# A change to a kernel

A Trainium2 kernel in raw Bass. Each change is traced through the code before it is run; then its result is given, and at the end why.

## The inputs

From the reference program:

~~~python
D_MODEL = 1024
BATCH = 1
SEQ = 1024
DEPTH = 1
DEC_BATCH = 8
DEC_SEQ = 8
PAST_LEN = 2048
PAGE_SIZE = 128
D_ATTN = D_MODEL // 2
D_CONV = D_MODEL - D_ATTN
HEAD_DIM = 64
N_HEADS = D_ATTN // HEAD_DIM
N_KV_HEADS = 2
KV_DIM = N_KV_HEADS * HEAD_DIM
WINDOW = 128
BLOCK = 128
CONV_WIDTH = 31
CONV_GROUPS = 8
MEM_LEN = 256
MEM_HEADS = 4
MEM_HEAD_DIM = D_MODEL // MEM_HEADS
N_GROUPS = 4
EXPERTS_PER_GROUP = 8
N_EXPERTS = N_GROUPS * EXPERTS_PER_GROUP
TOP_K = 2
D_EXPERT = D_MODEL // 4
D_IN = D_ATTN + 2 * KV_DIM + 2 * D_CONV
EPS = 1e-6
NEG_INF = -1e30
kernel_name = 'hymba_swa_conformer_hmoe_step'
~~~

The reference program's inputs, by name, type and shape:

~~~text
x_prompt: float32 [1, 1024, 1024]
x_sample: float32 [8, 8, 1024]
cache_swa_k: float32 [1, 8, 128, 2, 64]
cache_swa_v: float32 [1, 8, 128, 2, 64]
state_conv: float32 [1, 8, 30, 512]
cache_mem_k: float32 [1, 8, 256, 4, 256]
cache_mem_v: float32 [1, 8, 256, 4, 256]
mem_prompt: float32 [1, 256, 1024]
norm_mix_g: float32 [1, 1024]
w_in: float32 [1, 1024, 1792]
q_norm_g: float32 [1, 64]
k_norm_g: float32 [1, 64]
attn_sinks: float32 [1, 8]
conv_dw_w: float32 [1, 31, 512]
conv_dw_b: float32 [1, 512]
conv_ln_g: float32 [1, 512]
conv_ln_b: float32 [1, 512]
w_out: float32 [1, 1024, 1024]
norm_xa_g: float32 [1, 1024]
norm_mem_g: float32 [1, 1024]
w_mq: float32 [1, 1024, 1024]
w_mk: float32 [1, 1024, 1024]
w_mv: float32 [1, 1024, 1024]
mq_norm_g: float32 [1, 256]
mk_norm_g: float32 [1, 256]
w_mo: float32 [1, 1024, 1024]
norm_ffn_g: float32 [1, 1024]
w_router_group: float32 [1, 1024, 4]
b_router_group: float32 [1, 4]
w_router_expert: float32 [1, 1024, 32]
b_router_expert: float32 [1, 32]
w_exp_gate: float32 [1, 32, 1024, 256]
w_exp_up: float32 [1, 32, 1024, 256]
w_exp_down: float32 [1, 32, 256, 1024]
~~~

## The kernel

This version passes the check below. Parts that the changes do not touch are left out, as marked.

~~~python
import numpy as np
import concourse.bass as bass
from concourse import mybir
from contextlib import ExitStack
D = 1024
DC = D // 128
SEQ, DEC_B, DEC_T = 1024, 8, 8
NS = DEC_B * DEC_T
NTOK = SEQ + NS
HEADS, HD, KVH = 8, 64, 2
CONV, TAPS = 512, 31
CC = CONV // 128
PAST = TAPS - 1
DIN = 512 + 2 * 128 + 2 * CONV
MEM, MH, MHD = 256, 4, 256
# ... lines 16 to 36 stand in the diff
    CAT[_n] = (_at, _at + _w)
    _at += _w
NCONST = _at
def shape_constants():
    c = np.zeros((128, NCONST), np.float32)
    p = np.arange(128)
    def put(name, v):
        c[:v.shape[0], CAT[name][0]:CAT[name][1]] = v
# ... lines 45 to 52 left out
    rows = []
    for kv in range(KVH):
        slope = 2.0 ** -(4.0 * kv + j + 1)
        for g in range(2):
            same = (4 * g + b4)[:, None] == (t // DEC_T)[None, :]
            dist = np.concatenate([np.where(dc < 128, dc, MASKED), np.where(same & (dn >= 0), dn, MASKED)], 1)
            rows.append(-slope[:, None] / SCALE * dist)
# ... lines 60 to 101 stand in the diff
    def place(w, u):
        slot[w] = u
        count[u] += 1
        landed[w] = count[u]
# ... lines 106 to 115 left out
NEED, USES, WSLOT, LANDED, FREED, LOADS = weight_plan()
def build(nc, i, o):
    f32 = mybir.dt.float32
    i32 = mybir.dt.int32
    ALU = mybir.AluOpType
    ACT = mybir.ActivationFunctionType
    X = mybir.AxisListType.X
    ctx = ExitStack()
    with ctx:
        def sb(name, cols, dt=f32, rows=128):
            return ctx.enter_context(nc.sbuf_tensor(name, [rows, cols], dt))
        def sem(name):
            return ctx.enter_context(nc.semaphore(name))
        W = sb("W", 38912)
        RIN, ROUT, RMQ, RMO = 0, 14336, 22528, 30720
        G = sb("G", 12800)
        cst = sb("cst", 256)
        ident, meanw = cst[:, 0:128], cst[:, 128:256]
# ... lines 134 to 140 left out
        LG = sb("LG", NT * 36)
        WR = sb("WR", DC * 36)
        gate_1 = sb("gate_1", 1)
        idxs = sb("idxs", 4, i32)
# ... lines 145 to 150 stand in the diff
            n = int(np.prod(dims))
            v = base[:, off:off + n]
            if len(dims) == 2:
                return v.rearrange("p (a b) -> p a b", a=dims[0])
            if len(dims) == 3:
                return v.rearrange("p (a b c) -> p a b c", a=dims[0], b=dims[1])
            if len(dims) == 4:
                return v.rearrange("p (a b c d) -> p a b c d", a=dims[0], b=dims[1], c=dims[2])
            return v
# ... lines 160 to 179 left out
        S = view(W, RMO, HEADS, 256)
# ... lines 181 to 218 left out
        S2S = view(W, ROUT, 2, MEM)
# ... lines 220 to 230 stand in the diff
            v = view(W, _t[0], *dims)
# ... lines 232 to 240 stand in the diff
            v = view(G, _r[0], *dims)
# ... lines 242 to 250 stand in the diff
        SLOT = [(0, 4096), (6144, 10240), (RMQ, RMQ + 4096), (RMO, RMO + 4096)]
# ... lines 252 to 255 left out
        ZG = [view(W, ROUT + 1024 * r, D) for r in range(2)]
# ... lines 257 to 261 left out
        B = [ctx.enter_context(nc.psum_tensor(f"bank{k}", [128, 512], f32)) for k in range(8)]
# ... lines 263 to 279 left out
        M = {n: sem(n) for n in """c_in memg_in small_in bc_in win_in wout_in wmq_in wmo_in dist_in wr_in skv_in rconst_in
            moved_out vec_tdone vec_ready mhalf_ready mean_eps
            x_sq x_rs x_rt z_ready zt_done ht_ready
            mk_done mv_done mk_sq mk_ssq mk_rs mk_normed mkn_ready mv_ready mkt_done mktA_ready mktD_ready mem_out
            pq_done pub_done qn_ready kn_ready v_ready kvu_out
            ub_sig u_ready qT_done uT_done kT_done qT_ready uT_ready kT_ready
# ... lines 286 to 293 left out
        AFTER, ALIAS = {}, {}
        for name, (first, count) in {
# ... lines 296 to 344 left out
            "r_rows": ("mkn_ready", 2),
# ... lines 346 to 351 stand in the diff
        for name, first in ALIAS.items():
# ... lines 353 to 359 left out
        wgu_in, zg_in, added = ring("wgu_in", SLOTS), ring("zg_in", 2), ring("added", YBUFS)
# ... lines 361 to 364 left out
        def wait_add(eng, n):
            eng.wait_ge(added[n % YBUFS], adds_upto(n))
        ADDS0 = adds_upto((NB - 1) // YBUFS * YBUFS)
        def bc(ap, n, axis):
            if axis == 2:
                return ap[:, :, None].to_broadcast([ap.shape[0], ap.shape[1], n])
            return ap[:, None, :].to_broadcast([ap.shape[0], n, ap.shape[1]])
# ... lines 372 to 378 left out
        def load_gate_up(eng, e, u):
            eng.dma_start(WGU[u][:, 0], expert_rows("w_exp_gate", e, DC)).then_inc(wgu_in[u], 16)
            eng.dma_start(WGU[u][:, 1], expert_rows("w_exp_up", e, DC)).then_inc(wgu_in[u], 16)
        def load_down(eng, e, u):
            eng.dma_start(WD[u], expert_rows("w_exp_down", e, 2)).then_inc(wdn_in[u], 16)
# ... lines 384 to 398 left out
        def _(sp):
# ... lines 400 to 445 left out
            for it in range(NT + 2):
# ... lines 447 to 458 left out
                if s1 == 0:
# ... lines 460 to 462 left out
                    for b in range(DEC_B):
                        rows = slice(b * DEC_T, (b + 1) * DEC_T)
                        sp.dma_start(o["swa_k_s"][0, b, 128 - DEC_T:128].rearrange("t h d -> t (h d)"), KN[rows, :]).then_inc(M["kvu_out"], 16)
                        sp.dma_start(o["swa_v_s"][0, b, 128 - DEC_T:128].rearrange("t h d -> t (h d)"), VV[0][rows, :]).then_inc(M["kvu_out"], 16)
                        sp.dma_start(o["conv_s"][0, b, PAST - DEC_T:PAST], U[rows, :]).then_inc(M["kvu_out"], 16)
# ... lines 468 to 483 left out
                if 5 <= s3 <= 7:
# ... lines 485 to 490 stand in the diff
                sp.dma_start(MKB[b % 2], i["cache_mem_k"][0, b].rearrange("(h p) e d -> p h (e d)", p=128)).then_inc(mk_in[b % 2], 16)
# ... lines 492 to 498 left out
            for it in range(NT + 2):
                s1, s2, s3 = it, it - 1, it - 2
                if it == 0:
                    sp.dma_start(RC, kc[:, CAT["tri"][0]:NCONST]).then_inc(M["rconst_in"], 16)
# ... lines 503 to 519 left out
                        sp.dma_start(MVB[b], i["cache_mem_v"][0, b].rearrange("(h p) e d -> p h (e d)", p=128)).then_inc(mv_in[b % 4], 16)
# ... lines 521 to 535 stand in the diff
                    for k in range(4):
# ... lines 537 to 553 stand in the diff
            for n in range(NB):
                if n + 1 < NB and FREED[n + 1]:
                    sp.wait_ge(M["gu_done"], n + 2)
                    for w in FREED[n + 1]:
                        load_gate_up(sp, expert_id(w), WSLOT[w])
# ... lines 559 to 568 stand in the diff
                    load_down(sp, e, 0)
# ... lines 570 to 573 left out
        def _(pool):
# ... lines 575 to 577 left out
            def rsqrt(src, dst, rs_sem, mul):
                pool.tensor_scalar(dst, src, mul, EPS, ALU.mult, ALU.add).then_inc(M["mean_eps"], 1)
# ... lines 580 to 582 left out
                pool.tensor_tensor(dst, dst, half, ALU.pow).then_inc(M[rs_sem], 1)
# ... lines 584 to 618 left out
            def gather(col, landed, buf):
                pool.indirect_dma_start(out=buf, out_offset=None, in_=z3_d,
                                        in_offset=bass.IndirectOffsetOnAxis(ap=col, axis=0),
                                        bounds_check=NTOK - 1, oob_is_err=False).then_inc(landed, 16)
            def add_rows(at_p, at_s, buf, landed):
                pool.indirect_dma_start(out=yp_flat, out_offset=bass.IndirectOffsetOnAxis(ap=at_p, axis=0), in_=buf, in_offset=None,
                                        bounds_check=SEQ - 1, oob_is_err=False, compute_op=ALU.add).then_inc(landed, 16)
# ... lines 626 to 649 stand in the diff
                    for k in range(4):
                        pool.wait_ge(x2_out[k], 16 * len(range(k, NT, 4)))
                if n >= 3:
# ... lines 653 to 666 stand in the diff
# ... lines 667 to 675 left out
        def _(pe):
            pe.wait_ge(M["c_in"], 16)
            pe.wait_ge(M["memg_in"], 16)
            pe.transpose(B[6][:, 0:8], STAGE[0:8, :], ident[0:8, 0:8]).then_inc(M["vec_tdone"], 1)
# ... lines 680 to 952 left out
            def turn_memory(b):
                pe.wait_ge(mk_in[b % 2], 16 * (b // 2 + 1))
                for mt in range(2):
                    for half, (got, done) in enumerate((("mkbA_ready", "mkb_tA"), ("mkbD_ready", "mkb_tD"))):
# ... lines 957 to 960 left out
                        bank = B[(4 if mt == 0 else 0) + half]
# ... lines 962 to 965 left out
            def route_rank(s4):
                n4 = rows_of(s4)
# ... lines 968 to 972 left out
            def route_table(s4):
                n4 = rows_of(s4)
                pe.wait_ge(M["r_rows"], AFTER["r_rows"] + s4 + 1)
# ... lines 976 to 988 stand in the diff
                s1, s2, s3, s4 = it, it - 1, it - 2, it - 3
                if s1 < NT:
# ... lines 991 to 994 left out
                    if s1 >= 3:
                        pe.wait_ge(M["h3_ready"], AFTER["h3_ready"] + 2 * (s1 - 2))
                        pe.wait_ge(M["lg_ready"], AFTER["lg_ready"] + s1 - 2)
# ... lines 998 to 1118 left out
                if 0 < s2 < NT:
# ... lines 1120 to 1130 stand in the diff
                    for c in range(4):
                        k = 4 * half + c
# ... lines 1133 to 1142 stand in the diff
                        mm = pe.matmul(B[2 + par][lo:hi, :], HG[par][:, c, lo:hi], WGU[u][:, :, c, :], start=(c == 0), stop=(c == DC - 1), skip_group_check=True)
# ... lines 1144 to 1154 left out
            def expert_step(n):
                p = n % 2
                if n + 1 < NB:
                    pe.wait_ge(M["hg_ready"], n * 2 + 4)
                    weights_of(n + 1, wgu_in, 32, [0] * SLOTS)
                    if n:
                        pe.wait_ge(M["ab_ready"], n)
                    gate_up(tiles_of(n + 1), 1 - p).then_inc(M["gu_done"], 1)
                pe.wait_ge(M["ab_ready"], n + 1)
                if n == OVER_AT + 1:
                    pe.wait_ge(M["over_ready"], 1)
                for c in range(2):
                    mm = pe.transpose(B[4 + p][:, c * 128:(c + 1) * 128], AB[p][:, c * 128:(c + 1) * 128], ident)
                mm.then_inc(M["at_done"], 1)
# ... lines 1169 to 1174 stand in the diff
                    for k in range(2 * NT):
# ... lines 1176 to 1183 left out
            pe.wait_ge(M["route_ready"], 1)
# ... lines 1185 to 1191 left out
            for n in range(NB):
# ... lines 1193 to 1201 stand in the diff
                    pe.wait_ge(wgu_in[0], n * 32 + 32 * LOADS[0])
                    gate_up([(0, 128, 0)], 0).then_inc(M["over_gu"], 1)
                    pe.wait_ge(M["ab_ready"], n + NB)
# ... lines 1205 to 1214 left out
        def _(act):
            act.wait_ge(M["vec_tdone"], 1)
            act.activation(cvec[:, 0:8], B[6][:, 0:8], ACT.Copy).then_inc(M["vec_ready"], 1)
            def sum_sq(n, rows, src, junk=JUNK):
                act.activation(junk[0:rows, :], src[0:rows, :], ACT.Square, accum_out=st[0:rows, n % 2:n % 2 + 1]).then_inc(M["x_sq"], 1)
# ... lines 1220 to 1476 left out
            def expert_step(n):
# ... lines 1478 to 1484 left out
                act.wait_ge(M["dn_done"], n * 2 + 1)
# ... lines 1486 to 1494 stand in the diff
                    act.activation(AT[0], B[4][:, 0:256].rearrange("p (c t) -> p c t", c=2), ACT.Copy).then_inc(M["over_atr"], 1)
# ... lines 1496 to 1499 left out
        def _(dve):
            steps = [0]
            def link(ins):
                steps[0] += 1
                ins.then_inc(M["dve"], 1)
                dve.wait_ge(M["dve"], steps[0])
# ... lines 1506 to 1578 left out
            for it in range(NT + 2):
# ... lines 1580 to 1724 left out
                if s2 == NT - 1:
                    dve.wait_ge(M["conv_tap"], CC * TAPS * s2 + CC * DVE_TAPS)
                    dve.wait_ge(M["fold_done"], 1)
                    dve.tensor_tensor(Y[s2], Y[s2], B[3][:, :].rearrange("p (c t) -> p c t", c=CC), ALU.add).then_inc(M["conv_tap"], CC * (TAPS - DVE_TAPS))
# ... lines 1729 to 1737 left out
            def route_hot(s3):
                n = rows_of(s3)
                lg, top, key, sel = LG[0:n, 36 * s3:36 * s3 + 36], T_TOP[0:n, :], T_KEY[0:n, :], T_SEL[0:n, :]
                og = T_OG[0:n, :]
                def first_max(oh, x, best, w):
# ... lines 1743 to 1745 left out
                    link(dve.tensor_scalar(oh, key[:, 0:w], top[:, 3:4], None, ALU.is_equal))
# ... lines 1747 to 1754 stand in the diff
                link(dve.tensor_scalar(lg[:, 0:NG], lg[:, 0:NG], top[:, 0:1], None, ALU.subtract))
# ... lines 1756 to 1764 left out
                dve.tensor_tensor(RM[0:n, :], RO[0:n, 0, :], RO[0:n, 1, :], ALU.add).then_inc(M["r_hot"], 1)
            def route_rows(s4):
                n = rows_of(s4)
                keep, gate = LG[0:n, 36 * s4 + 5:36 * s4 + 9], LG[0:n, 36 * s4 + 9:36 * s4 + 11]
                part = T_GATE[0:n, :]
# ... lines 1770 to 1774 left out
                dve.tensor_scalar(RR[0:n, 1, :], iota[0:n, :], keep[:, 1:2], None, ALU.is_equal).then_inc(M["r_rows"], 1)
# ... lines 1776 to 1780 left out
                dve.tensor_scalar(RQ[0:n, 1, 1, :], RO[0:n, 1, :], gate[:, 1:2], None, ALU.mult).then_inc(M["r_gates"], 1)
# ... lines 1782 to 1817 stand in the diff
            for it in range(1, NT + 3):
# ... lines 1819 to 1895 left out
                if s1 < NT:
# ... lines 1897 to 1899 left out
                    dve.tensor_reduce(st[0:n1, 32:36], Z[0:n1, :].rearrange("p (h d) -> p h d", h=MH), X, ALU.add).then_inc(M["q2_ssq"], 1)
# ... lines 1901 to 1906 left out
# ... lines 1907 to 1912 stand in the diff
                if 0 <= s3 < NT:
                    route_hot(s3)
                if 0 <= s2 < NT:
                    xr = XB(s2)
                    for half in range(2):
# ... lines 1918 to 1950 stand in the diff
                    a.then_inc(M["r_rows"], 1)
            def route_eids():
                link(dve.tensor_tensor(RE3, bc(o16, NE, 2), bc(RBASE[:, 1:33], OVER, 1), ALU.is_ge))
# ... lines 1954 to 1970 stand in the diff
                    got = B[5 - n % 2][:, 256:256 + 2 * OVER].rearrange("p (k e) -> p k e", k=2)
                    link(dve.tensor_scalar(R_TOK, got[:, 0, :], PAD_TOK, None, ALU.add))
                    dve.tensor_copy(idx_i[:, NR:NSLOT], R_TOK)
# ... lines 1974 to 1980 stand in the diff
# ... lines 1981 to 1984 left out
            def expert_step(n):
                p = n % 2
# ... lines 1987 to 1993 stand in the diff
# ... lines 1994 to 1999 left out
# ... lines 2000 to 2008 stand in the diff
                    activate(0, EB[0], AB[0], gate_1[:, 0:1]).then_inc(M["ab_ready"], 1)
# ... lines 2010 to 2037 left out
~~~

## The check

Each version is built for the chip and then run in the instruction-level simulator with its race detector on. The run must end, and the outputs must be finite and agree with the reference within bounds. A version can fail by a data race, a semaphore race, a deadlock, NaN or inf, wrong values, a read of memory that it has not written, or a refusal by the build. The simulator fills memory that was never written with NaN and refuses most reads of bytes that still belong to an earlier tile.

## Change 1, to the kernel above

~~~diff
--- before.py
+++ after.py
@@ -16,21 +16,37 @@
 NG, EPG = 4, 8
 NE, FE = 32, 256
 NT = 9
-WIDE, PART = 96, 32
-NR = NE * 3 // 4
-STATIC_OVER, OVER = 4, 22
+PART = 32
+NR = 24
+OVER = 28
 NSLOT = NR + OVER
-NB = NR + STATIC_OVER
+NB = NR
 EVEN = (NB + 1) // 2
+POS = 256
+SORT_TILE = 5
 SLOTS, YBUFS = 6, 3
 PAD_TOK = 4096.0
-OVER_AT = 5
+OVER_AT = 6
 DVE_TAPS = 23
 EPS = 1e-6
 MASKED = 1e30
 SCALE, MSCALE = HD ** -0.5, MHD ** -0.5
-CONSTS = [("ident", 128), ("mean", 128), ("dist", 256), ("dist_s", 772), ("tri", 128), ("ones", 128),
-          ("iota", 128), ("tri33", 33), ("tok", NT), ("thr", 8), ("o16", OVER)]
+CAPS = ((7, 5, 4, 4, 4, 3, 3, 3), (4, 3, 3, 3, 3, 3, 2, 2), (4, 3, 3, 3, 2, 2, 2, 2), (4, 3, 2, 2, 2, 2, 2, 2))
+def rank_of(g, j):
+    return EPG * g + j
+COLUMNS = [((0, 0, 0, 2), (3, 2, 0, 2)), ((0, 3, 0, 2), (3, 4, 0, 2)), ((0, 4, 0, 2), (3, 6, 0, 2)), ((1, 0, 0, 2), (2, 3, 0, 2)),
+           ((1, 6, 0, 2), (2, 5, 0, 2)), ((1, 7, 0, 2), (2, 6, 0, 2)), ((1, 5, 0, 2), (2, 7, 0, 2)),
+           ((0, 0, 2, 2), (3, 3, 0, 2)), ((0, 3, 2, 2), (3, 5, 0, 2)), ((0, 4, 2, 2), (3, 7, 0, 2)), ((1, 0, 2, 2), (2, 4, 0, 2)),
+           ((0, 0, 4, 3), (3, 1, 0, 1)), ((1, 1, 0, 3), (2, 2, 0, 1)), ((0, 5, 0, 3), (3, 1, 1, 1)), ((1, 2, 0, 3), (2, 2, 1, 1)),
+           ((0, 6, 0, 3), (3, 1, 2, 1)), ((1, 3, 0, 3), (2, 2, 2, 1)), ((1, 4, 0, 3), (2, 3, 2, 1)), ((2, 1, 0, 3), (1, 5, 2, 1)),
+           ((0, 7, 0, 3), (3, 0, 3, 1)), ((3, 0, 0, 3), (0, 1, 4, 1)), ((0, 1, 0, 4),), ((0, 2, 0, 4),), ((2, 0, 0, 4),)]
+BLOCKS = [22, 12, 1, 10, 8, 14, 7, 3, 0, 17, 19, 16, 21, 20, 4, 11, 18, 15, 6, 9, 23, 13, 5, 2]
+FIRST = [rank_of(*b[0][0:2]) for b in COLUMNS]
+SECOND = [rank_of(*b[1][0:2]) for b in COLUMNS if len(b) == 2]
+FAR = [rank_of(0, 0), rank_of(0, 1)]
+NSEL = len(FIRST) + len(SECOND)
+CONSTS = [("ident", 128), ("mean", 128), ("dist", 256), ("dist_s", 772), ("tri", 128), ("sel", NSEL + 2), ("caps", NE), ("ones", 128),
+          ("iota", POS), ("tri33", 33), ("tok", NT), ("thr", 8), ("o16", OVER)]
 CAT = {}
 _at = 0
 for _n, _w in CONSTS:
@@ -60,42 +76,24 @@
     put("dist_s", np.concatenate(rows + [(j[:, None] == np.arange(4)[None, :]) * 1.0], 1))
     put("tri", (p[:, None] < p[None, :]) * 1.0)
     put("ones", np.ones((128, 128)))
-    put("iota", np.tile(p[None, :], (128, 1)))
+    put("iota", np.tile(np.arange(POS)[None, :], (128, 1)))
     put("tri33", (np.arange(32)[:, None] < np.arange(33)[None, :]) * 1.0)
     tok = np.zeros((128, NT))
     tok[:NS, 0] = SEQ + t - PAD_TOK
     for s in range(1, NT):
         tok[:, s] = (s - 1) * 128 + p - PAD_TOK
     put("tok", tok)
-    put("thr", np.tile(WIDE + 128.0 * np.arange(8)[None, :], (128, 1)))
+    put("thr", np.tile(128.0 * np.arange(8)[None, :], (128, 1)))
+    put("sel", np.tile(np.array(FIRST + SECOND + FAR, np.float32)[None, :], (128, 1)))
+    put("caps", np.tile(32.0 * np.array(CAPS, np.float32).reshape(1, NE), (128, 1)))
     put("o16", np.tile(np.arange(OVER)[None, :], (128, 1)))
     return c
 def rows_of(s):
     return NS if s == 0 else 128
-def block_order():
-    order = []
-    for q in range(NE // 4):
-        order += [("e", 3 * q + r) for r in range(3)]
-        if 3 <= q < 3 + STATIC_OVER:
-            order.append(("o", q - 3))
-    return order
-BLOCKS = block_order()
-def block_column(n):
-    kind, k = BLOCKS[n]
-    return k if kind == "e" else NR + k
-def wide_expert(k):
-    h, j, r = k // 12, k // 3 % 4, k % 3
-    return EPG * ((j + 1 + r) % NG) + 3 * h + r
-def part_expert(k):
-    h, j = k // 12, k // 3 % 4
-    return EPG * j + 6 + h
 def weight_plan():
     need, uses = [], {}
-    for n, (kind, k) in enumerate(BLOCKS):
-        if kind == "o":
-            uses[n] = [("o", k)]
-        else:
-            uses[n] = [("e", wide_expert(k)), ("e", part_expert(k))]
+    for n, at in enumerate(BLOCKS):
+        uses[n] = [rank_of(*chunk[0:2]) for chunk in COLUMNS[at]]
         need += [w for w in reversed(uses[n]) if w not in need]
     last = {w: n for n, ws in uses.items() for w in ws}
     slot, count, landed, freed = {}, [0] * SLOTS, {}, {}
@@ -145,6 +143,8 @@
         samp_i = sb("samp_i", NSLOT, i32)
         idx_i = sb("idx_i", NSLOT, i32)
         eid_i = sb("eid_i", OVER + 1, i32)
+        rid_i = sb("rid_i", NE, i32)
+        cap_e = sb("cap_e", 1)
         mhalf = sb("mhalf", 1)
         st = sb("st", 96)
         def view(base, off, *dims):
@@ -220,11 +220,12 @@
         OS = view(W, ROUT + 512, 2, MHD)
         PTP = view(W, ROUT + 3072, 4, 4, 128)
         DIAG = view(W, RIN + 8192, TAPS - DVE_TAPS, CC, 128)
-        RC = W[:, ROUT + 7680:ROUT + 7680 + NCONST - CAT["tri"][0]]
+        RC_AT = ROUT + 8136 - (NCONST - CAT["tri"][0])
+        RC = W[:, RC_AT:ROUT + 8136]
         def rc(name):
             lo = CAT[name][0] - CAT["tri"][0]
             return RC[:, lo:lo + CAT[name][1] - CAT[name][0]]
-        tri, ones, iota, tri33, tok, thr, o16 = (rc(n) for n in ("tri", "ones", "iota", "tri33", "tok", "thr", "o16"))
+        tri, sel, caps, ones, iota, tri33, tok, thr, o16 = (rc(n) for n in ("tri", "sel", "caps", "ones", "iota", "tri33", "tok", "thr", "o16"))
         LG3 = view(LG, 0, NT, 36)
         _t = [ROUT + 6144]
         def tt(*dims):
@@ -232,9 +233,12 @@
             _t[0] += int(np.prod(dims))
             return v
         down8, T_TOP, T_KEY, T_OG, T_SEL, T_O = tt(8), tt(4), tt(EPG), tt(NG), tt(EPG), tt(2, EPG)
-        RO, RP3, RM, RR, RQ, TABLE = tt(2, NE), tt(2, NE), tt(NE), tt(2, 128), tt(2, 2, NE), tt(2, NE)
-        T_EXP, T_GATE, T_FLAG, T_SAMP = tt(NG), tt(3), tt(NE), tt(NE)
-        assert _t[0] <= ROUT + 7680 and NCONST - CAT["tri"][0] <= 456
+        RO, RP3, RM, RR, RQ, TABLE = tt(2, NE), tt(2, NE), tt(NE), tt(2, POS), tt(2, 2, NE), view(G, 12288, POS)
+        T_EXP, T_GATE, T_FLAG, T_SAMP, T_TOK = tt(NG), tt(3), tt(NR), tt(NR), tt(NR)
+        CNT, KEY, GCNT, GRANK, RANK, PERM, PSEL, OWN = tt(NE), tt(NE), tt(NG), tt(NG), tt(NE), tt(NE), tt(NSEL + 2), tt(1)
+        GCMP = tt(NG, NG)
+        ABOVE = RR[:, 0, :].rearrange("p (g e x) -> p g e x", g=NG, e=EPG)
+        assert _t[0] <= RC_AT
         RA = view(W, ROUT + 8136, NE)
         _r = [0]
         def rt(*dims):
@@ -242,9 +246,11 @@
             _r[0] += int(np.prod(dims))
             return v
         R_CNT, R_GT, ROV, RBASE = rt(1), rt(8), rt(128), rt(33)
+        R_ROOM = view(G, 9216 - 128, 128)
         R_RANK, R_EXP, R_BASE, R_FL, R_ROW, R_GATE = (rt(2 * NT) for _ in range(6))
         RE2, RG8, RE3, R_EID = rt(2 * NT, NE), rt(2 * NT, 8), rt(OVER, NE), rt(OVER)
-        R_TOK, R_FLAG = rt(OVER), rt(OVER)
+        R_TOK, R_FLAG, R_CAP = rt(OVER), rt(OVER), rt(NE)
+        RE4 = RE3.rearrange("p k e -> p (k e)")[:, 0:2 * NT * NE].rearrange("p (t e) -> p t e", e=NE)
         assert _r[0] <= 2048
         RRO, RQO = view(G, 9216, 2 * NT, 128), view(G, 11520, 2 * NT, 2, OVER)
         gate_s = dwT[:, 0:NSLOT]
@@ -346,6 +352,12 @@
             "r_acc": ("mktD_ready", 2),
             "r_table": ("vec_tdone", 2),
             "r_exp": ("sst_ready", 2),
+            "r_part": ("memg_in", 16),
+            "r_perm": ("bc_in", 80),
+            "r_eid": ("dist_in", 16),
+            "eid_ready": ("c_in", 16),
+            "r_tt": ("skv_in", 80),
+            "r_place": ("win_in", 64),
         }.items():
             AFTER[name] = count
             ALIAS[name] = first
@@ -485,6 +497,8 @@
                     s = s3 - 5
                     sp.wait_ge(x1_out[(s + 3) % 4], 32)
                     sp.dma_start(XB(s)[0:rows_of(s), :], tok_rows(x1_d, s)).then_inc(x1_in[s], 16)
+            def expert_id(r):
+                return sp.value_load(rid_i[0:1, r:r + 1], min_val=0, max_val=NE - 1)
             def load_keys(b):
                 sp.wait_ge(M["mkb_tA"], AFTER["mkb_tA"] + 2 * b - 2)
                 sp.wait_ge(M["mkb_tD"], AFTER["mkb_tD"] + 2 * b - 2)
@@ -521,15 +535,13 @@
                 if 0 <= s2 < NT:
                     sp.wait_ge(M["x2_ready"], AFTER["x2_ready"] + 2 * s2 + 2)
                     sp.dma_start(y_rows(s2), XB(s2)[0:rows_of(s2), :]).then_inc(x2_out[s2 % 4], 16)
-                if s2 == 2:
+                if s1 == NT - 1:
                     sp.wait_ge(M["mvb_used"], DEC_B)
-                    for u in range(2):
-                        load_gate_up(sp, NEED[u][1], u)
-                        load_down(sp, NEED[u][1], u)
-                if s1 == NT - 1:
                     sp.wait_ge(M["mq_done"], AFTER["mq_done"] + 2 * NT)
-                    load_gate_up(sp, NEED[2][1], 2)
-                    load_down(sp, NEED[2][1], 2)
+                    sp.wait_ge(M["eid_ready"], AFTER["eid_ready"] + 1)
+                    for u in range(3):
+                        load_gate_up(sp, expert_id(NEED[u]), u)
+                        load_down(sp, expert_id(NEED[u]), u)
             sp.wait_ge(M["mo_done"], AFTER["mo_done"] + 2 * NT)
             for u in range(3, SLOTS):
                 if u == 5:
@@ -537,17 +549,8 @@
                         sp.wait_ge(x2_out[k], 16 * len(range(k, NT, 4)))
                     sp.wait_ge(zg_in[0], 16)
                     sp.wait_ge(zg_in[1], 16)
-                load_gate_up(sp, NEED[u][1], u)
-                load_down(sp, NEED[u][1], u)
-            over_e = {}
-            def expert_id(w):
-                kind, k = w
-                if kind == "e":
-                    return k
-                if k not in over_e:
-                    sp.wait_ge(M["over_ready"], 1)
-                    over_e[k] = sp.value_load(eid_i[0:1, k:k + 1], min_val=0, max_val=NE - 1)
-                return over_e[k]
+                load_gate_up(sp, expert_id(NEED[u]), u)
+                load_down(sp, expert_id(NEED[u]), u)
             sp.wait_ge(M["gu_done"], 1)
             for w in FREED[0]:
                 load_gate_up(sp, expert_id(w), WSLOT[w])
@@ -559,10 +562,11 @@
                 sp.wait_ge(M["dn_done"], 2 * n + 2)
                 for w in FREED[n]:
                     load_down(sp, expert_id(w), WSLOT[w])
-            total = sp.value_load(eid_i[0:1, OVER:OVER + 1], min_val=0, max_val=OVER)
+            sp.wait_ge(M["over_ready"], 1)
+            total = sp.value_load(eid_i[0:1, OVER:OVER + 1], min_val=0, max_val=OVER + 1)
             with sp.If(total > 1):
-                with sp.Fori(1, OVER - STATIC_OVER + 1) as n:
-                    e = sp.value_load(eid_i[0:1, bass.ds(n + (STATIC_OVER - 1), 1)], min_val=0, max_val=NE - 1)
+                with sp.Fori(1, OVER + 1) as n:
+                    e = sp.value_load(eid_i[0:1, bass.ds(n - 1, 1)], min_val=0, max_val=NE - 1)
                     sp.wait_ge(M["over_yA"], n + (AFTER["over_yA"] - 1))
                     sp.wait_ge(M["over_yD"], n + (AFTER["over_yD"] - 1))
                     load_gate_up(sp, e, 0)
@@ -626,24 +630,20 @@
                 pool.indirect_dma_start(out=ys_flat, out_offset=bass.IndirectOffsetOnAxis(ap=at_s, axis=0), in_=buf, in_offset=None,
                                         bounds_check=NS - 1, oob_is_err=False, compute_op=ALU.add).then_inc(landed, 16)
             def add_block(n):
-                at = block_column(n)
+                at = BLOCKS[n]
                 pool.wait_ge(M["yb_readyA"], n + 1)
                 pool.wait_ge(M["yb_readyD"], n + 1)
                 if n >= 2:
                     wait_add(pool, n - 2)
-                if n >= 1 and "o" in (BLOCKS[n][0], BLOCKS[n - 1][0]):
-                    wait_add(pool, n - 1)
                 add_rows(idx_i[:, at:at + 1], samp_i[:, at:at + 1], YB[n % YBUFS], added[n % YBUFS])
             pool.wait_ge(M["route_ready"], 1)
             pool.wait_ge(M["z3_out"], 16 * NT)
             for n in range(2):
-                gather(idx_i[:, n:n + 1], zg_in[n], ZG[n])
+                gather(idx_i[:, BLOCKS[n]:BLOCKS[n] + 1], zg_in[n], ZG[n])
             for n in range(NB + 3):
                 if n + 2 < NB:
                     pool.wait_ge(M["zt4_done"], 2 * n + 2)
-                    if BLOCKS[n + 2] == ("o", 0):
-                        pool.wait_ge(M["over_ready"], 1)
-                    at = block_column(n + 2)
+                    at = BLOCKS[n + 2]
                     gather(idx_i[:, at:at + 1], zg_in[n % 2], ZG[n % 2])
                 if n == 3:
                     pool.wait_ge(M["gate_ready"], 1)
@@ -653,14 +653,15 @@
                     add_block(n - 3)
             pool.wait_ge(zg_in[0], 16 * EVEN)
             pool.wait_ge(M["zt4_done"], 2 * NB)
-            total = pool.value_load(eid_i[0:1, OVER:OVER + 1], min_val=0, max_val=OVER)
+            pool.wait_ge(M["over_ready"], 1)
+            total = pool.value_load(eid_i[0:1, OVER:OVER + 1], min_val=0, max_val=OVER + 1)
             with pool.If(total > 1):
                 for n in range(NB - YBUFS, NB):
                     wait_add(pool, n)
-                with pool.Fori(1, OVER - STATIC_OVER + 1) as n:
-                    pool.tensor_copy(idxs[:, 0:1], idx_i[:, bass.ds(n + (NR + STATIC_OVER - 1), 1)])
-                    pool.tensor_copy(idxs[:, 1:2], samp_i[:, bass.ds(n + (NR + STATIC_OVER - 1), 1)])
-                    pool.tensor_copy(gate_1[:, :], gate_s[:, bass.ds(n + (NR + STATIC_OVER - 1), 1)]).then_inc(M["idx_copied"], 1)
+                with pool.Fori(1, OVER + 1) as n:
+                    pool.tensor_copy(idxs[:, 0:1], idx_i[:, bass.ds(n + (NR - 1), 1)])
+                    pool.tensor_copy(idxs[:, 1:2], samp_i[:, bass.ds(n + (NR - 1), 1)])
+                    pool.tensor_copy(gate_1[:, :], gate_s[:, bass.ds(n + (NR - 1), 1)]).then_inc(M["idx_copied"], 1)
                     pool.wait_ge(M["idx_copied"], n)
                     pool.sem_inc(M["gather_go"], 1)
                     gather(idxs[:, 0:1], zg_in[0], ZG[0])
@@ -976,13 +977,24 @@
                 if s4 < NT - 1:
                     pe.wait_ge(M["r_gates"], s4 + 1)
                 cols = 2 if s4 < NT - 1 else 1
+                if s4 == SORT_TILE:
+                    pe.wait_ge(M["r_part"], AFTER["r_part"] + 1)
+                    pe.matmul(B[3][:, 320:320 + NE], ones, RA, start=True, stop=True)
                 for k in range(2):
-                    mm = pe.matmul(B[3][:, 64:64 + cols * NE], RR[0:n4, k, :], RQ[0:n4, k, 0:cols, :], start=(k == 0), stop=(k == 1))
+                    mm = pe.matmul(B[3][0:cols * NE, 64:64 + POS], RQ[0:n4, k, 0:cols, :].rearrange("p c e -> p (c e)"), RR[0:n4, k, :], start=(k == 0), stop=(k == 1))
                 mm.then_inc(M["r_table"], 1)
+            def expert_numbers():
+                pe.wait_ge(M["r_perm"], AFTER["r_perm"] + 1)
+                pe.wait_ge(M["lg_ready"], AFTER["lg_ready"] + SORT_TILE + 2)
+                pe.matmul(B[1][0:1, 64:64 + NE], tok[0:NE, 1:2], PERM[0:NE, :], start=True, stop=True).then_inc(M["r_eid"], 1)
+            def place(bank, lo):
+                rows = slice(lo, lo + NE)
+                pe.matmul(bank[:, 320:320 + NSEL], TABLE[rows, 0:128], PSEL[rows, 0:NSEL], start=True, stop=True)
+                pe.matmul(bank[:, 320 + NSEL:322 + NSEL], TABLE[rows, 128:POS], PSEL[rows, NSEL:NSEL + 2], start=True, stop=True).then_inc(M["r_place"], 1)
             def last_gates():
                 pe.wait_ge(M["r_gates"], NT)
                 for k in range(2):
-                    mm = pe.matmul(B[6][:, 0:NE], RR[:, k, :], RQ[:, k, 1, :], start=(k == 0), stop=(k == 1))
+                    mm = pe.matmul(B[6][NE:2 * NE, 0:POS], RQ[:, k, 1, :], RR[:, k, :], start=(k == 0), stop=(k == 1))
                 mm.then_inc(M["r_gtable"], 1)
             pe.wait_ge(M["x1_ready"], 2 * NT)
             for it in range(1, NT + 3):
@@ -1120,11 +1132,15 @@
                     if s4 >= 0:
                         pe.wait_ge(M["r_acc"], AFTER["r_acc"] + s4 + 1)
                     output_half(1)
+                if s4 == SORT_TILE:
+                    expert_numbers()
+            pe.wait_ge(M["r_tt"], AFTER["r_tt"] + 1)
+            place(B[3], 0)
             pe.wait_ge(M["r_tot"], 1)
             pe.matmul(B[5][0:32, 256:257], RA, ones[:, 0:1], start=True, stop=True).then_inc(M["r_cnt"], 1)
             last_gates()
-            pe.wait_ge(M["r_ov"], 1)
-            pe.matmul(B[5][:, 320:353], ROV[0:32, :], tri33[0:32, :], start=True, stop=True).then_inc(M["r_base"], 1)
+            pe.wait_ge(M["r_tt"], AFTER["r_tt"] + 2)
+            place(B[6], NE)
             def turn_rows(n, u, rows_in, count, banks=(0, 1)):
                 pe.wait_ge(rows_in, count)
                 for half in range(2):
@@ -1133,10 +1149,8 @@
                         mm = pe.transpose(B[half][:, c * 128:(c + 1) * 128], ZG[u][:, k * 128:(k + 1) * 128], ident)
                     yield mm
             def tiles_of(n):
-                if len(USES[n]) == 1:
-                    return [(0, 128, WSLOT[USES[n][0]])]
-                u, part = (WSLOT[w] for w in USES[n])
-                return [(lo, lo + PART, u if lo < WIDE else part) for lo in range(0, 128, PART)]
+                slots = [WSLOT[rank_of(*chunk[0:2])] for chunk in COLUMNS[BLOCKS[n]] for _ in range(chunk[3])]
+                return [(PART * k, PART * k + PART, u) for k, u in enumerate(slots)]
             def gate_up(tiles, par):
                 for c in range(DC):
                     for lo, hi, u in tiles:
@@ -1169,6 +1183,10 @@
                 if n + 2 < NB:
                     for mm in turn_rows(n, p, zg_in[p], (n // 2 + 2) * 16):
                         mm.then_inc(M["zt4_done"], 1)
+                if n == 1:
+                    pe.wait_ge(M["r_ov"], 1)
+                    pe.matmul(B[5][:, 320:353], ROV[0:32, :], tri33[0:32, :], start=True, stop=True)
+                    pe.matmul(B[5][:, 353:353 + NE], R_ROOM[0:32, :], ident[0:NE, 0:NE], start=True, stop=True).then_inc(M["r_base"], 1)
                 pe.wait_ge(M["at_ready"], n + 1)
                 if n == OVER_AT:
                     pe.wait_ge(M["r_rows"], AFTER["r_rows"] + NT + 1)
@@ -1193,9 +1211,9 @@
                 expert_step(n)
             pe.wait_ge(M["yb_readyA"], NB)
             pe.wait_ge(M["yb_readyD"], NB)
-            total = pe.value_load(eid_i[0:1, OVER:OVER + 1], min_val=0, max_val=OVER)
+            total = pe.value_load(eid_i[0:1, OVER:OVER + 1], min_val=0, max_val=OVER + 1)
             with pe.If(total > 1):
-                with pe.Fori(1, OVER - STATIC_OVER + 1) as n:
+                with pe.Fori(1, OVER + 1) as n:
                     for mm in turn_rows(0, 0, zg_in[0], n * 16 + 16 * EVEN):
                         mm.then_inc(M["over_t"], 1)
                     pe.wait_ge(M["over_h"], AFTER["over_h"] + n * 2)
@@ -1486,9 +1504,10 @@
                 act.activation(YB[n % YBUFS][:, 0:512], B[6][:, :], ACT.Copy).then_inc(M["yb_readyA"], 1)
             for n in range(NB):
                 expert_step(n)
-            total = act.value_load(eid_i[0:1, OVER:OVER + 1], min_val=0, max_val=OVER)
+            act.wait_ge(M["over_ready"], 1)
+            total = act.value_load(eid_i[0:1, OVER:OVER + 1], min_val=0, max_val=OVER + 1)
             with act.If(total > 1):
-                with act.Fori(1, OVER - STATIC_OVER + 1) as n:
+                with act.Fori(1, OVER + 1) as n:
                     act.wait_ge(M["over_gu"], AFTER["over_gu"] + n)
                     act.activation(EB[0], B[2][:, 0:FE], ACT.Silu).then_inc(M["over_e"], 1)
                     act.wait_ge(M["over_at"], AFTER["over_at"] + n)
@@ -1747,8 +1766,8 @@
                 if s3 == 0:
                     dve.wait_ge(M["rconst_in"], 16)
                     link(dve.memset(RA, 0.0))
-                    link(dve.memset(TABLE[:, 0, :], PAD_TOK))
-                    link(dve.memset(TABLE[:, 1, :], 0.0))
+                    link(dve.memset(TABLE[0:NE, :], PAD_TOK))
+                    link(dve.memset(TABLE[NE:2 * NE, :], 0.0))
                     link(dve.tensor_scalar(down8, iota[:, 0:8], -1.0, 8.0, ALU.mult, ALU.add))
                 dve.wait_ge(M["lg_ready"], AFTER["lg_ready"] + s3 + 1)
                 first_max(og, lg[:, 0:NG], top[:, 0:1], NG)
@@ -1782,36 +1801,63 @@
                 a = dve.tensor_tensor(RA[0:n, :], RA[0:n, :], RM[0:n, :], ALU.add)
                 if s4 == NT - 1:
                     a.then_inc(M["r_tot"], 1)
+                elif s4 == SORT_TILE:
+                    a.then_inc(M["r_part"], 1)
+                    dve.wait_ge(M["r_part"], AFTER["r_part"] + 1)
                 else:
                     link(a)
                 link(dve.tensor_tensor(RP3[0:n], RO[0:n], bc(iota[0:n, 0:NE], 2, 1), ALU.mult))
                 link(dve.tensor_reduce(keep[:, 2:4], RP3[0:n], X, ALU.add))
-            def place_blocks(dst, src):
-                blocks = dst[:, 0:NR].rearrange("p (h j r) -> p h j r", h=2, j=NG)
-                table = src.rearrange("p (g k) -> p k g", g=NG)
-                for r in range(3):
-                    dve.tensor_copy(blocks[WIDE:128, :, :, r], table[PART * r:PART * r + PART, 6:8, :])
-                for r in range(3):
-                    wide = src[0:WIDE, :].rearrange("p (g k) -> p g k", g=NG)[:, :, 0:6].rearrange("p g (h r) -> p h g r", h=2)
-                    turn = NG - 1 - r
-                    dve.tensor_copy(blocks[0:WIDE, :, 0:turn, r], wide[:, :, NG - turn:NG, r])
-                    a = dve.tensor_copy(blocks[0:WIDE, :, turn:NG, r], wide[:, :, 0:NG - turn, r])
-                return a
+            def place_blocks(dst, bank):
+                near, far = bank[:, 320:320 + NSEL], bank[:, 320 + NSEL:322 + NSEL]
+                second = near[:, NR:NSEL]
+                link(dve.tensor_copy(dst[:, 0:NR], near[:, 0:NR]))
+                dve.tensor_copy(dst[0:64, 7:11], near[64:128, 7:11])
+                dve.tensor_copy(dst[0:96, 11:12], far[0:96, 0:1])
+                link(dve.tensor_copy(dst[64:128, 0:11], second[0:64, 0:11]))
+                dve.tensor_copy(dst[96:128, 11:13], second[0:32, 11:13])
+                dve.tensor_copy(dst[96:128, 13:15], second[32:64, 13:15])
+                dve.tensor_copy(dst[96:128, 15:19], second[64:96, 15:19])
+                dve.tensor_copy(dst[96:128, 19:20], second[96:128, 19:20])
+                return dve.tensor_copy(dst[96:128, 20:21], far[0:32, 1:2])
+            def route_sort():
+                link(dve.tensor_reduce(GCNT, CNT.rearrange("p (g e) -> p g e", g=NG), X, ALU.add))
+                link(dve.scalar_tensor_tensor(GCNT, iota[:, 0:NG], -1.0 / 8, GCNT, ALU.mult, ALU.add))
+                link(dve.scalar_tensor_tensor(KEY, iota[:, 0:NE], -1.0 / 64, CNT, ALU.mult, ALU.add))
+                link(dve.tensor_tensor(GCMP, bc(GCNT, NG, 1), bc(GCNT, NG, 2), ALU.is_gt))
+                link(dve.tensor_reduce(GRANK, GCMP, X, ALU.add))
+                keys = KEY.rearrange("p (g e) -> p g e", g=NG)
+                link(dve.tensor_tensor(ABOVE, keys[:, :, None, :].to_broadcast([128, NG, EPG, EPG]), keys[:, :, :, None].to_broadcast([128, NG, EPG, EPG]), ALU.is_gt))
+                ranks = RANK.rearrange("p (g e) -> p g e", g=NG)
+                link(dve.tensor_reduce(ranks, ABOVE, X, ALU.add))
+                link(dve.scalar_tensor_tensor(ranks, bc(GRANK, EPG, 2), float(EPG), ranks, ALU.mult, ALU.add))
+                link(dve.tensor_tensor(RP3[0:64], ident[0:64, 0:64].rearrange("p (k e) -> p k e", k=2), bc(RANK[0:64, :], 2, 1), ALU.mult))
+                link(dve.tensor_reduce(OWN[0:64, :], RP3[0:64].rearrange("p k e -> p (k e)"), X, ALU.add))
+                dve.tensor_scalar(PERM[0:NE, :], iota[0:NE, 0:NE], OWN[0:NE, :], None, ALU.is_equal).then_inc(M["r_perm"], 1)
+                link(dve.tensor_scalar(PSEL[0:64, :], sel[0:64, :], OWN[0:64, :], None, ALU.is_equal))
+                dve.wait_ge(M["r_perm"], AFTER["r_perm"] + 1)
+                link(dve.tensor_tensor(KEY[0:NE, :], PERM[0:NE, :], caps[0:NE, :], ALU.mult))
+                link(dve.tensor_reduce(cap_e[0:NE, :], KEY[0:NE, :], X, ALU.add))
             def samples(dst, flag, src):
                 link(dve.tensor_scalar(flag, src, float(SEQ), 2.0 * PAD_TOK, ALU.is_lt, ALU.mult))
                 link(dve.scalar_tensor_tensor(dst, src, float(-SEQ), flag, ALU.add, ALU.add))
             def route_add(s4):
                 dve.wait_ge(M["r_table"], AFTER["r_table"] + s4 + 1)
                 if s4 < NT - 1:
-                    link(dve.tensor_tensor(TABLE, TABLE, B[3][:, 64:64 + 2 * NE].rearrange("p (k e) -> p k e", k=2), ALU.add))
+                    link(dve.tensor_tensor(TABLE[0:2 * NE, :], TABLE[0:2 * NE, :], B[3][0:2 * NE, 64:64 + POS], ALU.add))
+                if s4 == SORT_TILE:
+                    link(dve.tensor_copy(CNT, B[3][:, 320:320 + NE]))
                 if s4 == NT - 1:
-                    link(dve.tensor_tensor(TABLE[:, 0, :], TABLE[:, 0, :], B[3][:, 64:64 + NE], ALU.add))
-                    place_blocks(idx_i, TABLE[:, 0, :]).then_inc(M["route_ready"], 1)
+                    dve.tensor_tensor(TABLE[0:NE, :], TABLE[0:NE, :], B[3][0:NE, 64:64 + POS], ALU.add).then_inc(M["r_tt"], 1)
+                    dve.wait_ge(M["r_place"], AFTER["r_place"] + 1)
+                    link(place_blocks(T_TOK, B[3]))
+                    dve.tensor_copy(idx_i[:, 0:NR], T_TOK).then_inc(M["route_ready"], 1)
                     dve.wait_ge(M["r_gtable"], 1)
-                    link(dve.tensor_tensor(TABLE[:, 1, :], TABLE[:, 1, :], B[6][:, 0:NE], ALU.add))
-                    samples(T_SAMP, T_FLAG, TABLE[:, 0, :])
-                    place_blocks(samp_i, T_SAMP)
-                    place_blocks(gate_s, TABLE[:, 1, :]).then_inc(M["gate_ready"], 1)
+                    dve.tensor_tensor(TABLE[NE:2 * NE, :], TABLE[NE:2 * NE, :], B[6][NE:2 * NE, 0:POS], ALU.add).then_inc(M["r_tt"], 1)
+                    samples(T_SAMP, T_FLAG, T_TOK)
+                    dve.tensor_copy(samp_i[:, 0:NR], T_SAMP)
+                    dve.wait_ge(M["r_place"], AFTER["r_place"] + 2)
+                    place_blocks(gate_s, B[6]).then_inc(M["gate_ready"], 1)
                 else:
                     dve.sem_inc(M["r_acc"], 1)
             norm_z(NT + 3, rows_of(1), XB(1))
@@ -1907,6 +1953,8 @@
                     for half in range(2):
                         dve.tensor_tensor(QN2[0:n1, 2 * half:2 * half + 2, :], B[4 + half][held(s1, half), :].rearrange("p (h d) -> p h d", h=2),
                                           bc(st[0:n1, 36 + 2 * half:38 + 2 * half], MHD, 2), ALU.mult).then_inc(M["q2n_ready"], 1)
+                if s4 == SORT_TILE:
+                    route_sort()
                 if 0 <= s3 < NT:
                     dve.wait_ge(M["rt_done"], AFTER["rt_done"] + s3 + 1)
                     dve.tensor_tensor(LG[0:n3, 36 * s3:36 * s3 + 36], B[1][0:n3, 0:36], br_bc[0:n3, :], ALU.add).then_inc(M["lg_ready"], 1)
@@ -1918,33 +1966,42 @@
                         dve.wait_ge(M["mo_done"], AFTER["mo_done"] + 2 * s2 + half + 1)
                         cols = slice(512 * half, 512 * half + 512)
                         dve.tensor_tensor(xr[0:n2, cols], B[2 + half][held(s2, half), :], xr[0:n2, cols], ALU.add).then_inc(M["x2_ready"], 1)
-            def route_bases():
+                if s4 == SORT_TILE:
+                    dve.wait_ge(M["r_eid"], AFTER["r_eid"] + 1)
+                    dve.tensor_scalar(rid_i[0:1, :], B[1][0:1, 64:64 + NE], PAD_TOK, None, ALU.add).then_inc(M["eid_ready"], 1)
+            def route_counts():
                 dve.wait_ge(M["r_cnt"], 1)
-                link(dve.tensor_copy(R_CNT[0:32, :], B[5][0:32, 256:257]))
+                link(dve.tensor_tensor(R_CNT[0:32, :], B[5][0:32, 256:257], cap_e[0:32, :], ALU.subtract))
                 link(dve.tensor_scalar(R_GT[0:32, :], thr[0:32, :], R_CNT[0:32, :], None, ALU.is_lt))
                 link(dve.tensor_reduce(R_CNT[0:32, :], R_GT[0:32, :], X, ALU.add))
+                link(dve.tensor_copy(R_ROOM[0:32, :], cap_e[0:32, 0:1].to_broadcast([32, 128])))
                 dve.tensor_copy(ROV[0:32, :], R_CNT[0:32, 0:1].to_broadcast([32, 128])).then_inc(M["r_ov"], 1)
+            def route_bases():
                 dve.wait_ge(M["r_base"], 1)
                 link(dve.tensor_copy(RBASE, B[5][:, 320:353]))
+                link(dve.tensor_copy(R_CAP, B[5][:, 353:353 + NE]))
             def route_gates():
                 link(dve.tensor_copy(R_GATE.rearrange("p (k t) -> p t k", k=2), LG3[:, :, 9:11]))
             def route_slots():
                 link(dve.tensor_copy(R_RANK.rearrange("p (k t) -> p t k", k=2), LG3[:, :, 5:7]))
                 link(dve.tensor_copy(R_EXP.rearrange("p (k t) -> p t k", k=2), LG3[:, :, 7:9]))
                 link(dve.tensor_tensor(RE2, bc(iota[:, 0:NE], 2 * NT, 1), bc(R_EXP, NE, 2), ALU.is_equal))
+                link(dve.tensor_tensor(RE4, RE2, bc(R_CAP, 2 * NT, 1), ALU.mult))
+                link(dve.tensor_reduce(R_BASE, RE4, X, ALU.add))
+                link(dve.tensor_tensor(R_RANK, R_RANK, R_BASE, ALU.subtract))
                 link(dve.tensor_tensor(RE2, RE2, bc(RBASE[:, 0:NE], 2 * NT, 1), ALU.mult))
                 link(dve.tensor_reduce(R_BASE, RE2, X, ALU.add))
                 link(dve.tensor_tensor(RG8, bc(R_RANK, 8, 2), bc(thr, 2 * NT, 1), ALU.is_ge))
                 link(dve.tensor_reduce(R_FL, RG8, X, ALU.add))
                 link(dve.scalar_tensor_tensor(R_ROW, R_FL, -128.0, R_RANK, ALU.mult, ALU.add))
-                link(dve.tensor_scalar(R_ROW, R_ROW, 128.0 - WIDE, None, ALU.add))
+                link(dve.tensor_scalar(R_ROW, R_ROW, 128.0, None, ALU.add))
                 link(dve.tensor_tensor(R_BASE, R_BASE, R_FL, ALU.add))
                 link(dve.tensor_scalar(R_FL, R_FL, 1.0, None, ALU.min))
                 link(dve.tensor_tensor(R_EXP, R_BASE, R_FL, ALU.mult))
                 link(dve.tensor_scalar(R_EXP, R_EXP, -1.0, None, ALU.add))
             def route_over(k0, k1):
                 for k in range(k0, k1):
-                    dve.tensor_scalar(RRO[:, k, :], iota, R_ROW[:, k:k + 1], None, ALU.is_equal)
+                    dve.tensor_scalar(RRO[:, k, :], iota[:, 0:128], R_ROW[:, k:k + 1], None, ALU.is_equal)
                     dve.tensor_scalar(RQO[:, k, 0, :], o16, R_EXP[:, k:k + 1], tok[:, k % NT:k % NT + 1], ALU.is_equal, ALU.mult)
                     a = dve.tensor_scalar(RQO[:, k, 1, :], o16, R_EXP[:, k:k + 1], R_GATE[:, k:k + 1], ALU.is_equal, ALU.mult)
                 if k1 == 2 * NT:
@@ -1954,17 +2011,20 @@
                 link(dve.tensor_reduce(R_EID, RE3, X, ALU.add))
                 link(dve.tensor_scalar(R_EID, R_EID, float(NE - 1), None, ALU.min))
                 link(dve.tensor_copy(eid_i[:, 0:OVER], R_EID))
-                link(dve.tensor_scalar(eid_i[:, OVER:OVER + 1], RBASE[:, 32:33], float(1 - STATIC_OVER), 0.0, ALU.add, ALU.max))
+                link(dve.tensor_scalar(eid_i[:, OVER:OVER + 1], RBASE[:, 32:33], 1.0, 0.0, ALU.add, ALU.max))
             def route_rest(n):
                 if n == 0:
                     route_gates()
+                    route_counts()
                 elif n == 1:
+                    route_bases()
+                elif n == 2:
                     route_slots()
-                elif n == 2:
+                elif n == 3:
                     route_over(0, NT)
-                elif n == 3:
+                elif n == 4:
                     route_over(NT, 2 * NT)
-                elif n == 4:
+                elif n == 5:
                     route_eids()
                 elif n == OVER_AT:
                     dve.wait_ge(M["r_table"], AFTER["r_table"] + NT + 1)
@@ -1974,7 +2034,6 @@
                     samples(R_EID, R_FLAG, R_TOK)
                     dve.tensor_copy(samp_i[:, NR:NSLOT], R_EID)
                     dve.tensor_copy(gate_s[:, NR:NSLOT], got[:, 1, :]).then_inc(M["over_ready"], 1)
-            route_bases()
             def take_rows(banks, buf, done, count, ready):
                 for half in range(2):
                     dve.wait_ge(done, count + half)
@@ -1987,7 +2046,7 @@
                 dve.wait_ge(M["gu_exp"], n + 1)
                 if n >= 2:
                     dve.wait_ge(M["at_done"], n - 1)
-                at = block_column(n)
+                at = BLOCKS[n]
                 activate(p, EB[p], AB[p], gate_s[:, at:at + 1]).then_inc(M["ab_ready"], 1)
                 if n + 2 < NB:
                     take_rows(None, HG[p], M["zt4_done"], n * 2 + 5, M["hg_ready"])
@@ -2000,9 +2059,10 @@
             take_rows(None, HG[1], M["zt4_done"], 3, M["hg_ready"])
             for n in range(NB):
                 expert_step(n)
-            total = dve.value_load(eid_i[0:1, OVER:OVER + 1], min_val=0, max_val=OVER)
+            dve.wait_ge(M["over_ready"], 1)
+            total = dve.value_load(eid_i[0:1, OVER:OVER + 1], min_val=0, max_val=OVER + 1)
             with dve.If(total > 1):
-                with dve.Fori(1, OVER - STATIC_OVER + 1) as n:
+                with dve.Fori(1, OVER + 1) as n:
                     take_rows(None, HG[0], M["over_t"], n * 2 + (2 * NB - 1), M["over_h"])
                     dve.wait_ge(M["over_e"], AFTER["over_e"] + n)
                     dve.wait_ge(M["idx_copied"], n)
~~~

### Trace

1. The hunks, in order.
- Constants: NB=24, OVER=28, POS=256, OVER_AT=6; CAPS, COLUMNS, BLOCKS, `sel` and `caps` are added; `thr` loses WIDE.
- Buffers: `rid_i` and `cap_e` are new. RC is placed by its size, TABLE moves to G 12288, R_ROOM takes G 9088..9216, and RE4 overlays RE3.
- Semaphores: six aliases are added (r_part, r_perm, r_eid, eid_ready, r_tt, r_place).
- SP: all weight loads go through `expert_id(r)`, which reads `rid_i`.
- Pool: block columns come from BLOCKS, and the extra add wait is gone.
- PE: the table is transposed in B[3]; `expert_numbers` (B[1]) and `place` (B[3], B[6]) are added; the base matmuls move into expert step 1 on B[5].
- DVE: `route_sort`, the new `place_blocks`, and `route_counts` split from `route_bases`.
- All engines: the overflow loop runs 1..28.

2. Space. NSEL = 24+21 = 45. RC holds 128+47+32+128+256+33+9+8+28 = 669 columns, so RC_AT = ROUT+7467. The tt list adds 48+800+79+184+16 = 1127 and ends at ROUT+7271, below RC_AT. The rt list ends at 2010, below 2048. RE4 needs 576 of RE3's 896. TABLE ends at 12544 of 12800.

3. Does RQO run into TABLE? RQO is 11520+18*2*28, ending at 12528, and overlaps TABLE from 12288. RQO is first written at `route_rest(3)`. TABLE's last reader is `place(B[6], NE)`, and DVE passes `dve.wait_ge(M["r_place"], AFTER["r_place"] + 2)` before that. This is ordered.

4. Sort. CNT[e] is the column sum of RA over the six tiles 0..5. GCMP[i,j] = GCNT[j] > GCNT[i], so its sum is the group rank; ABOVE does the same within a group. The tie breaks of 1/8 and 1/64 keep keys distinct. OWN[p] = RANK[p%32] for 64 rows. The product of `tok[0:NE,1:2]` (e-4096) with PERM gives e-4096 for rank r, and adding PAD_TOK restores e. ABOVE overlays RR[:,0,:], whose PE read of tile 5 ends at r_table 6. `route_add` must therefore run before `route_sort`; its call site is left out.

5. Can SP deadlock at it=8? SP waits `eid_ready`+1, given by DVE at the end of it=8 (s4=5). DVE needs r_eid; PE needs r_perm and `lg_ready` count 7, which DVE gives for s3=6 in the same trip before it waits on r_eid. The printed waits form no cycle. Writing B[1] after that lg_ready also keeps PE off DVE's logit read.

6. Table shapes. lhsT is 64 columns and rhs 256, so the output is B[3][0:64, 64:320]; the count matmul uses 320:352 and is complete before the k=0 start. The last tile writes 32 rows. `last_gates` writes B[6][32:64], at column tile 32. K=32 operands at partition 32 in `place` share their start. All legal.

7. `place_blocks` against COLUMNS. Columns 7..10 start at chunk 2, matching near[64:128]. Column 11 starts at chunk 4, position 128, matching far 0. Second chunks 0..10 start at 0 with size 2; 11, 12 at 0; 13, 14 at 1; 15..18 at 2; 19 at 3; column 20 at 4, far 1. Each agrees with the copy. Chunk sums agree with CAPS, for instance (0,0): 2+2+3 = 7 and (0,1): 4+1 = 5.

8. Is the removed `wait_add(pool, n - 1)` needed? `add_block` still waits for n-2, so neighbours may overlap. The groups alternate {0,3} and {1,2}, except 21 then 20, which share only expert rank (0,1). A token meets one expert once, so these rows are disjoint. The accumulate hazard named for DMA does not arise.

9. Overflow arithmetic. R_CNT becomes the count of thresholds below cnt-cap. A rank below its cap gives R_FL=0 and R_EXP=-1, matching no slot. R_ROOM transposed against ident gives the cap of each expert on all rows. The values look right.

10. The moved base matmuls. PE step 1 has p=1: `mm = pe.transpose(B[4 + p][:, c * 128:(c + 1) * 128], ...)` writes B[5][:, 0:256] and increments at_done. Next comes `turn_rows`, which waits only on zg_in and writes B[0] and B[1]. Then `pe.wait_ge(M["r_ov"], 1)` and `pe.matmul(B[5][:, 320:353], ...)`, with a second into 353:385. Only after both stands `pe.wait_ge(M["at_ready"], n + 1)`.

11. What orders those matmuls behind the evacuation of B[5][:, 0:256] into AT? The reader starts once at_done reaches 2 and its completion is at_ready 2, which PE has not yet waited for. r_ov comes from DVE's `route_counts`, called at n==0. zg_in comes from Pool's gather, gated by zt4_done. None passes through the AT copy of step 1. The copy's own line is left out, but the overflow path copies AT from B[4][:, 0:256] on ACT, and at_ready guards the normal one.

12. Disjoint columns do not help. The Trainium skill's PSUM page says two engines on one bank and quadrant collide even at different addresses, so the guard must be by bank. Both accesses cover all 128 partitions of B[5]. The older block at OVER_AT comes after at_ready and uses `B[5 - n % 2]`, the other bank; this one does neither.

13. Does DVE add another? `route_bases` reads B[5] at n=1 after r_base, with PE done there; no printed wait separates that read from the AT copy of step 1, but the place of its call within the step is left out. PE's next write to B[5] is step 3, after ab_ready 4, so that side closes.

14. R_ROOM at G 9088 is written at n=0. If XB(8) occupies 8192..9216 of G, its store counted by x2_out would still be reading there; XB's offset is left out, so this stays open. Register use of the many `expert_id` loads is likewise open; the Trainium skill does not say.

15. Weighing. Sorting, placement, caps, add order and overlays close on printed lines. The B[5] access of expert step 1 does not: a PE write sits between at_done and at_ready on the bank being drained. `turn_rows` gives time for the copy to finish, so a purely timed detector could miss it, but nothing orders it. The forecast is a PSUM bank conflict, reported as a data race.

Verdict before the run: it fails with a data race (chance of passing: 36 in 100).

### Result

The version failed with a data race.

~~~text
PsumBankConflict: PSUM bank conflict (core 0): Activation READ(bank5) and the earlier PE WRITE(bank5) both use PSUM bank 5, partitions 0-31, and nothing orders them: the earlier instruction is PE instruction #2434 and engine Activation is only synchronized with PE instructions through #2424.
Prior Instruction I-4897 :  PE Matmult out=[dt.float32@bank5_set+353:[[512, 128], [1, 32]]] in=[dt.float32@cst_set:[[256, 32], [1, 32]], dt.float32@G_set+9088:[[12800, 32], [1, 128]]] start_tensor_calc=True stop_tensor_calc=True tile_size=(32, 128) tile_position=(0, 0)  update:S[r_base]++1
Current Instruction I-7497 : ACT Activation wait:S[at_done]>=2 out=[dt.float32@W_set+21760:[[38912, 128], [1, 256]]] in=[dt.float32@bank5_set:[[512, 128], [1, 256]], 0, 1, 0] func=ActivationFunctionType.Copy  update:S[at_ready]++1
~~~

## Trying a fix

Steps 10 and 11 found it: PE #2434, the `R_ROOM` matmul at bank5+353, is the earlier write; I-7497 is ACT's AT copy, knowing PE only through #2424. Waiting for at_ready 2 before both matmuls closes it.

~~~diff
--- before.py
+++ after.py
@@ -1184,9 +1184,9 @@
                     for mm in turn_rows(n, p, zg_in[p], (n // 2 + 2) * 16):
                         mm.then_inc(M["zt4_done"], 1)
+                pe.wait_ge(M["at_ready"], n + 1)
                 if n == 1:
                     pe.wait_ge(M["r_ov"], 1)
                     pe.matmul(B[5][:, 320:353], ROV[0:32, :], tri33[0:32, :], start=True, stop=True)
                     pe.matmul(B[5][:, 353:353 + NE], R_ROOM[0:32, :], ident[0:NE, 0:NE], start=True, stop=True).then_inc(M["r_base"], 1)
-                pe.wait_ge(M["at_ready"], n + 1)
                 if n == OVER_AT:
                     pe.wait_ge(M["r_rows"], AFTER["r_rows"] + NT + 1)
~~~

At_ready 2 puts both matmuls behind ACT's copy, and r_base carries that order to `route_bases`. Step 3 writes B[5] only after ab_ready 4, so DVE's read is finished. The new wait puts r_base behind ACT's copy of step 1; the printed lines show no cycle, though ACT's own order is left out. No count or space changes. Later faults in the overflow tables or the expert loads may still be hidden, which is the main doubt. Chance of passing: 72 in 100.

The patched version passed the check.

The run confirms the order: both matmuls now follow `at_ready` 2, so the patch cures the fault, though the patched version was not run on a chip. It gives up only PE's freedom to issue them beside ACT's copy and keeps the rest of the change. The forecast that `ab_ready` 4 finishes DVE's read leans on the left-out call of `route_rest`, so that ordering is likely, not shown.

## Why change 1 failed

The rule that decides is the bank rule of the Trainium skill's PSUM page: two engines in one bank and quadrant need an order between them, whatever columns they use. Before the change, PE issued the base matmul ahead of the expert loop, before any step's transposes for the AT copy, so no such copy was under way.

On a chip (not run), accesses that overlap in time raise PSUM_COLLISION and colliding reads mostly return wrong data, so it is a real hazard.

The trace in hindsight. Steps 10 to 12 hold and decided it. A clause of step 1 is false, away from the deciding path: not all weight loads go through `expert_id(r)`, since the overflow loop takes its expert from `eid_i` by its own `sp.value_load`. Step 1 also counts BLOCKS as added, where the diff replaces it, and says that the base matmuls move, where only the one into 320:353 moved; the one into 353:385, which the message names, is new.

Step 11 inferred from the overflow path that ACT makes the copy; the message confirms it. Step 4's order of `route_add` before `route_sort` rested on a left-out line, and step 8 left unsaid that the routing appears to pick one group per token. Step 15's claim that sorting and overlays close on printed lines is false: the call site in step 4 is left out, and step 14 leaves R_ROOM open.

Step 13's second pair, DVE's read at n 1 beside ACT's copy, is ordered in the patched version, where `r_base` follows `at_ready` 2; whether it was ordered before rests on left-out lines, and the message does not report that pair. Step 14's R_ROOM doubt stays in code that passed, which clears it for the simulator only.

To carry over. When a small matmul is moved or added into a loop whose banks alternate by step parity, check that waits order it against every other engine's access to the same PSUM bank and quadrant, the reader of that very step included; unused columns give no protection.
